# A change to a kernel

A Trainium2 kernel in Tile. Each change is traced through the code before it is run; then its result is given, and at the end why.

## The inputs

From the reference program:

~~~python
D_MODEL = 2048
BATCH = 1
SEQ = 256
DEPTH = 1
PLE_DIM = 256
BLK = 128
EPS = 1e-6
A_HEAD_DIM = 128
A_WIDTH = D_MODEL // 2
A_HEADS = A_WIDTH // A_HEAD_DIM
A_BRANCHES = ((128, 1), (512, 4), (2048, 16))
B_HEAD_DIM = 64
B_WIDTH = D_MODEL - A_WIDTH
B_HEADS = B_WIDTH // B_HEAD_DIM
B_GROUP = 8
B_KV_HEADS = B_HEADS // B_GROUP
B_WINDOW = 128
MIX_WIDTH = A_WIDTH + B_WIDTH
IN_COLS = 3 * A_WIDTH + B_WIDTH + 2 * B_KV_HEADS * B_HEAD_DIM
N_GROUPS = 4
EXPERTS_PER_GROUP = 8
N_EXPERTS = N_GROUPS * EXPERTS_PER_GROUP
TOP_K = 2
D_EXPERT = D_MODEL // 8
kernel_name = "hymba_dilated_sinkswa_hiermoe_ple"
_drawn_inputs = setup_inputs
def setup_inputs(seed: int = 0) -> dict:
    key = jax.random.key(seed)
    ks = jax.random.split(key, 20)
    def nrm(k, shape, scale):
        return jax.random.normal(k, shape, jnp.float32) * scale
    return {
        "x": nrm(ks[0], (BATCH, SEQ, D_MODEL), 1.0),
        "p": nrm(ks[1], (DEPTH, BATCH, SEQ, PLE_DIM), 1.0),
        "w_in": nrm(ks[2], (DEPTH, D_MODEL, IN_COLS), D_MODEL ** -0.5),
        "w_out": nrm(ks[3], (DEPTH, MIX_WIDTH, D_MODEL), MIX_WIDTH ** -0.5),
        "sinks": nrm(ks[4], (DEPTH, B_HEADS), 1.0),
        "g_mix": 1.0 + nrm(ks[5], (DEPTH, D_MODEL), 0.02),
        "g_moe": 1.0 + nrm(ks[6], (DEPTH, D_MODEL), 0.02),
        "g_ple": 1.0 + nrm(ks[7], (DEPTH, D_MODEL), 0.02),
        "g_final": 1.0 + nrm(ks[8], (D_MODEL,), 0.02),
        "w_grp": nrm(ks[9], (DEPTH, D_MODEL, N_GROUPS), D_MODEL ** -0.5),
        "b_grp": nrm(ks[10], (DEPTH, N_GROUPS), 0.01),
        "w_exp": nrm(ks[11], (DEPTH, D_MODEL, N_GROUPS, EXPERTS_PER_GROUP), D_MODEL ** -0.5),
        "b_exp": nrm(ks[12], (DEPTH, N_GROUPS, EXPERTS_PER_GROUP), 0.01),
        "w_gate": nrm(ks[13], (DEPTH, N_EXPERTS, D_MODEL, D_EXPERT), D_MODEL ** -0.5),
        "w_up": nrm(ks[14], (DEPTH, N_EXPERTS, D_MODEL, D_EXPERT), D_MODEL ** -0.5),
        "w_down": nrm(ks[15], (DEPTH, N_EXPERTS, D_EXPERT, D_MODEL), D_EXPERT ** -0.5),
        "w_ple": nrm(ks[16], (DEPTH, PLE_DIM, D_MODEL), PLE_DIM ** -0.5),
        "w_ple_gate": nrm(ks[17], (DEPTH, D_MODEL, D_MODEL), D_MODEL ** -0.5),
    }
def setup_inputs(seed=0):
    import zlib
    import numpy as np
    out = dict(_drawn_inputs(seed))
    spreads = {}
    factors = {'g_ple': 39.959, 'g_final': 8.194, 'b_grp': 5.384, 'b_exp': 4.703}
    for name, (base, spread) in spreads.items():
        noise = np.random.default_rng([zlib.crc32(name.encode()), seed]).standard_normal(out[name].shape)
        drawn = base * np.exp(spread * noise) if base else spread * noise
        out[name] = __import__('jax').numpy.asarray(drawn.astype(out[name].dtype))
    for name, factor in factors.items():
        out[name] = (out[name] * factor).astype(out[name].dtype)
    return out
~~~

## The kernel

This version passes the check below. Parts that the changes do not touch are left out, as marked.

~~~python
import math
import numpy as np
import concourse.bass as bass
import concourse.tile as tile
from concourse import bacc, bass_utils, mybir
from concourse._compat import with_exitstack
from concourse.masks import make_identity
F32 = mybir.dt.float32
F32R = mybir.dt.float32r
BF16 = mybir.dt.bfloat16
I32 = mybir.dt.int32
U32 = mybir.dt.uint32
AF = mybir.ActivationFunctionType
ALU = mybir.AluOpType
AX = mybir.AxisListType
PSUM = bass.MemoryType.PSUM
P = 128
S = 256
D = 2048
NT = 2
NC = D // P
IN_COLS = 4352
AH = 8
BH = 16
BP = BH // 2
NG = 4
EPG = 8
NE = NG * EPG
GW = 8
NL = GW + NE
DE = 256
CAP = 32
PLE = 256
EPS = 1e-6
BIG = 1.0e30
DELAYS = (0, 2, 4, 5, 6)
CUT = (0, 0, 0, 4, 6)
W4 = 4
ON_V = (6, 7)
CUT_G = ()
LOOK = 4
SECOND = (0, 1)
BLOCKS = ((0, 512), (512, 512), (1024, 512), (1536, 256), (1792, 256))
CHUNK = [b // P for b, _ in BLOCKS]
WARM = (1, 1)
START = (6, 8)
PACE = ((0,) + (2,) * 7, (0,) + (2,) * 7, (2, 4, 4, 4), (4, 3, 1, 0))
QA, KA, VA, QB, KB = 0, 1024, 2048, 3072, 4096
class Ring:
    def __init__(self, nc):
        self.nc, self.slots, self.turn = nc, [], 0
    def grow(self, pool, n):
        self.slots += [[self.turn + 0.5, pool] for _ in range(n)]
    def tile(self, shape, name, dtype=F32, keep=False):
        self.turn += 1
        slot = min(self.slots, key=lambda s: s[0])
        slot[0] = math.inf if keep else self.turn
        self.last = slot
        return slot[1].tile(shape, dtype, name=name, tag="w")
    def load(self, view, shape, name):
        w = self.tile(shape, name)
        self.nc.sync.dma_start(w, view)
        return w
@with_exitstack
def layer(ctx, tc, T, out):
    nc = tc.nc
    V, A, G, PE = nc.vector, nc.scalar, nc.gpsimd, nc.tensor
    x = T["x"][0]
    w_in = T["w_in"][0]
    w_out = T["w_out"][0]
    const = ctx.enter_context(tc.tile_pool(name="const", bufs=1))
    ident = const.tile([P, P], F32, name="ident")
    ones = const.tile([P, P], F32, name="ones")
    eps = const.tile([P, 1], F32, name="eps")
    iota0 = const.tile([P, NE], F32, name="iota0")
    iota1 = const.tile([P, NE], F32, name="iota1")
    ones_b = const.tile([P, P], BF16, name="ones_b")
    triu_b = const.tile([P, P], BF16, name="triu_b")
    gmoe = const.tile([P, NC], F32, name="gmoe")
    gmoe_r = const.tile([P, NC], F32, name="gmoe_r")
    wcomb = const.tile([P, NT, NE], F32, name="wcomb")
    rank = const.tile([P, NT, NE], F32, name="rank")
    rstd1 = const.tile([P, NT], F32, name="rstd1")
    cnt_i = const.tile([P, 1], I32, name="cnt_i")
    sel = const.tile([P, P], F32, name="sel")
    brt = const.tile([P, NL], F32, name="brt")
    ss4 = const.tile([P, NT, 4], F32, name="ss4")
    hpool = ctx.enter_context(tc.tile_pool(name="hpool", bufs=1))
    h = hpool.tile([P, NT, D], F32, name="h")
    h_flat = h.rearrange("p t d -> p (t d)")
    ring1 = ctx.enter_context(tc.tile_pool(name="ring1", bufs=3))
    ring = Ring(nc)
    ring.grow(ring1, 3)
    pool_mix = tc.tile_pool(name="mix", bufs=1, reuse_waits="tile")
    mix = pool_mix.__enter__()
    mix_hi = mix.tile([P, NC, S], F32R, name="mix_hi")
    mix_lo = mix.tile([P, NC, S], F32R, name="mix_lo")
    gmix = mix.tile([P, NC], F32, name="gmix")
    sink = mix.tile([P, BH], F32, name="sink")
    nsink = mix.tile([P, BH], F32, name="nsink")
    wr = mix.tile([P, NC * NL + 96 - NL], F32, name="wr")
    wr_v = wr[:, 0 : NC * NL].rearrange("p (b c n) -> p b c n", b=4, c=4)
    def rows4(v):
        return v.rearrange("(b p c) -> p b c", b=4, c=4)
    make_identity(nc, ident)
    G.memset(ones, 1.0)
    A.dma_start(gmix.rearrange("p (b c) -> p b c", b=4), rows4(T["g_mix"][0]))
    w_in_v = w_in.rearrange("(b p c) n -> p b c n", b=4, c=4)
    first = [ring.tile([P, 2, 4, 512], "w") for _ in range(2)]
    def load_x(b):
        cs = slice(b * 512, (b + 1) * 512)
        for t in range(NT):
            nc.sync.dma_start(h[:, t, cs], x[t * P : (t + 1) * P, cs])
    for b in range(4):
        load_x(b)
        nc.sync.dma_start(first[b // 2][:, b % 2], w_in_v[:, b, :, QB : QB + 512])
    G.dma_start(sink, T["sinks"].to_broadcast([P, BH]))
    G.dma_start(gmoe, T["g_moe"][0].rearrange("(p c) -> p c", c=NC))
    G.dma_start(gmoe_r.rearrange("p (b c) -> p b c", b=4), rows4(T["g_moe"][0]))
    G.dma_start(brt[:, 0:NG], T["b_grp"].to_broadcast([P, NG]))
    G.dma_start(brt[:, GW:NL], T["b_exp"].rearrange("o g e -> o (g e)").to_broadcast([P, NE]))
    V.memset(eps, EPS)
    V.memset(brt[:, NG:GW], -BIG)
    def router_setup():
        G.memset(wr[:, NC * NL :], 0.0)
        G.memset(wr_v[:, :, :, NG:GW], 0.0)
        for b in range(4):
            rows = slice(b * 512, (b + 1) * 512)
            nc.sync.dma_start(wr_v[:, b, :, 0:NG], T["w_grp"][0][rows].rearrange("(p c) g -> p c g", c=4))
            nc.sync.dma_start(wr_v[:, b, :, GW:NL], T["w_exp"][0][rows].rearrange("(p c) g e -> p c (g e)", c=4))
        triu = qkv.tile([P, P], F32, name="triu", tag="bias", bufs=4)
        G.memset(triu, 1.0)
        G.affine_select(triu, triu, [[1, P]], ALU.is_ge, 0.0, base=0, channel_multiplier=-1)
        G.iota(iota0, [[1, NE]], base=0, channel_multiplier=0, allow_small_or_imprecise_dtypes=True)
        G.iota(iota1, [[1, NE]], base=1, channel_multiplier=0, allow_small_or_imprecise_dtypes=True)
        G.memset(sel, 0.0)
        for j in range(4):
            G.affine_select(sel[:, 0:32], sel[:, 0:32], [[1, 32]], ALU.not_equal, 1.0, base=32 * j, channel_multiplier=-1)
        V.tensor_copy(ones_b, ones)
        V.tensor_copy(triu_b, triu)
        wv = wr_v.rearrange("p b c n -> p (b c) n")
        V.tensor_tensor(wv, wv, gmoe_r.unsqueeze(2).to_broadcast([P, NC, NL]), ALU.mult)
    pool_split = tc.tile_pool(name="split", bufs=4, reuse_waits="tile")
    split = pool_split.__enter__()
    pool_qkv = tc.tile_pool(name="qkv", bufs=1, reuse_waits="tile")
    qkv = pool_qkv.__enter__()
    pool_xn = tc.tile_pool(name="xn", bufs=1, side="right", reuse_waits="tile")
    xn = pool_xn.__enter__()
    xn_hi = xn.tile([P, NC, S], F32R, name="xn_hi")
    xn_lo = xn.tile([P, NC, S], F32R, name="xn_lo")
    pool_mm = tc.tile_pool(name="ps_mm", bufs=2, space=PSUM, reuse_waits="tile")
    ps_mm = pool_mm.__enter__()
    pool_at = tc.tile_pool(name="ps_at", bufs=1, space=PSUM, reuse_waits="tile")
    ps_at = pool_at.__enter__()
    dist = qkv.tile([P, 2 * P], F32, name="dist")
    nlc_a = qkv.tile([P, 2 * P], F32, name="nlc_a")
    nlc_b = qkv.tile([P, 2 * P], F32, name="nlc_b")
    def distance_tables():
        di = qkv.tile([P, 2 * P], I32, name="di", tag="bias", bufs=4)
        m4 = qkv.tile([P, 2 * P], I32, name="m4", tag="bias", bufs=4)
        cc = qkv.tile([P, 2 * P], F32, name="cc", tag="bias", bufs=4)
        tmp = qkv.tile([P, 2 * P], F32, name="tmp", tag="bias", bufs=4)
        G.iota(dist, [[-1, 2 * P]], base=P, channel_multiplier=1, allow_small_or_imprecise_dtypes=True)
        G.iota(di, [[-1, 2 * P]], base=P, channel_multiplier=1)
        G.memset(nlc_b, 0.0)
        G.affine_select(nlc_b, nlc_b, [[-1, 2 * P]], ALU.is_ge, BIG, base=P, channel_multiplier=1)
        G.affine_select(nlc_b, nlc_b, [[1, 2 * P]], ALU.is_ge, BIG, base=-1, channel_multiplier=-1)
        V.tensor_scalar(cc, dist, float(P), None, ALU.is_le)
# ... lines 169 to 178 left out
    ssq = mix.tile([P, NT, 4], F32, name="ssq")
    rstd0 = mix.tile([P, NT], F32, name="rstd0")
    rb = qkv.tile([P, S], F32, name="rb")
    def x_block(b):
        h_v = h[:, :, b * 512 : (b + 1) * 512].rearrange("p t (q c) -> p t c q", c=4)
        for c in range(0, 4, 2):
            tp = ps_at.tile([P, 2, S], F32, name="tp", tag="S", bufs=2)
# ... lines 186 to 196 left out
    def x_squares(b):
        for t in range(NT):
            jk = qkv.tile([P, 512], F32, name="jk", tag="tt", bufs=2)
            hb = h[:, t, b * 512 : (b + 1) * 512]
            if t:
                V.tensor_tensor_reduce(jk, hb, hb, 1.0, 0.0, ALU.mult, ALU.add, ssq[:, t, b : b + 1])
            else:
                A.activation(jk, hb, AF.Square, accum_out=ssq[:, t, b : b + 1])
    def input_factor():
        V.tensor_reduce(rstd0, ssq, AX.X, ALU.add)
        A.activation(rstd0, rstd0, AF.Sqrt, bias=eps, scale=1.0 / D)
        V.reciprocal(rstd0, rstd0)
    def input_factor_rows():
        tp = ps_at.tile([P, 2, S], F32, name="tp", tag="S", bufs=2)
        for t in range(NT):
            rc = qkv.tile([P, P], F32, name="rc", tag="bias", bufs=4)
            V.tensor_scalar(rc, ones, rstd0[:, t : t + 1], None, ALU.mult)
            PE.matmul(tp[:, 0, t * P : (t + 1) * P], rc, ident, start=(t == 0), stop=True, skip_group_check=True)
        V.tensor_copy(rb, tp[:, 0, :])
    def split_w(wv, n):
        wh = split.tile([P, 512], F32R, name="wh", tag="wh")
        wl = split.tile([P, 512], F32R, name="wl", tag="wl")
        A.activation(wh[:, :n], wv, AF.Copy)
        V.tensor_tensor(wl[:, :n], wv, wh[:, :n].bitcast(F32), ALU.subtract)
        return wh, wl
    def chunk(ps, c, whl, n, token_major):
        wh, wl = whl
        if token_major:
            for t in range(NT):
# ... lines 226 to 230 left out
                PE.matmul(o, xl, wh[:, :n], start=False, stop=(c == NC - 1), skip_group_check=True)
        else:
            for f in range(n // P):
                o = ps[:, f * S : (f + 1) * S]
                fh = wh[:, f * P : (f + 1) * P]
                fl = wl[:, f * P : (f + 1) * P]
                PE.matmul(o, fh, xn_hi[:, c, :], start=(c == 0 and f % 2 == 0), stop=False, skip_group_check=True)
                PE.matmul(o, fh, xn_lo[:, c, :], start=False, stop=False, skip_group_check=True)
                PE.matmul(o, fl, xn_hi[:, c, :], start=False, stop=(c == NC - 1), skip_group_check=True)
    def load_columns(col, n, b0, nb):
        w = ring.tile([P, nb, 4, n], "w")
        for b in range(nb):
            nc.sync.dma_start(w[:, b], w_in_v[:, b0 + b, :, col : col + n])
        return w
    def projection(col, n, token_major, w=None, ahead=()):
        ps = ps_mm.tile([P, 1024], F32, name="ps", tag="mm")
        nb = 2 if n == 512 else 4
        ahead = list(ahead)
        for b0 in range(0, 4, nb):
            w = w if w is not None and b0 == 0 else load_columns(col, n, b0, nb)
            for k in range(4 * nb):
                whl = ahead.pop(0) if ahead else split_w(w[:, k // 4, k % 4, :], n)
                chunk(ps, 4 * b0 + k, whl, n, token_major)
        return ps
    def scaled(dst, ps, scale):
        n = dst.shape[1]
        V.scalar_tensor_tensor(
            dst, ps, scale, rb.unsqueeze(1).to_broadcast([P, n, S]), ALU.mult, ALU.mult
        )
    kpad = qkv.tile([P, 2, 2, S], F32, name="kpad")
    vb = qkv.tile([P, NT, P], F32, name="vb")
    qb = qkv.tile([P, BP, S], F32, name="qb")
    with tc.manual_schedule():
        ps = ps_mm.tile([P, 1024], F32, name="ps", tag="mm")
        def cut(n):
            return split_w(first[n // 8][:, n // 4 % 2, n % 4, :], 512)
        idle = ps_at.tile([P, 512], F32, name="idle", tag="O")
# ... lines 268 to 274 left out
        for n in range(NC):
            chunk(ps, n, ahead.pop(0), 512, False)
            if n + 3 < NC:
                ahead.append(cut(n + 3))
            else:
                ahead.append(split_w(kv_w[:, 0, n + 3 - NC, :], 256))
            if n in (0, 4, 8):
# ... lines 282 to 293 left out
    vbt = qkv.tile([P, S], F32, name="vbt")
    V.tensor_tensor(vbt, ps[:, S : 2 * S], rb, ALU.mult)
    tp = ps_at.tile([P, 2, S], F32, name="tp", tag="S", bufs=2)
    for t in range(NT):
        PE.transpose(tp[:, 0, t * P : (t + 1) * P], vbt[:, t * P : (t + 1) * P], ident)
    A.copy(vb.rearrange("p t d -> p (t d)"), tp[:, 0, :])
    V.tensor_scalar(nsink, sink, -1.0, None, ALU.mult)
    distance_tables()
    def head_bias(slope, nlc):
        nb = qkv.tile([P, 2 * P], F32, name="nb", tag="bias", bufs=4)
        G.tensor_scalar(nb, dist, slope, None, ALU.mult)
        G.tensor_tensor(nb, nb, nlc, ALU.add)
        return nb
    def normalise(pr, den, n):
        rec = qkv.tile([P, 4], F32, name="rec", tag="rec", bufs=3)
        V.reciprocal(rec[:, : 2 * n], den[:, : 2 * n])
        for i in range(n):
            V.tensor_scalar(pr[:, i, 0:P], pr[:, i, 0:P], rec[:, 2 * i : 2 * i + 1], None, ALU.mult)
            V.tensor_scalar(pr[:, i, P:384], pr[:, i, P:384], rec[:, 2 * i + 1 : 2 * i + 2], None, ALU.mult)
    def masked_exp(tt, pr, i, s0, s1, nb, first, nm, den):
        V.tensor_tensor_reduce(tt[:, i, 0:P], s0, nb[:, P : 2 * P], 1.0, first, ALU.add, ALU.min, nm[:, 2 * i : 2 * i + 1])
        V.tensor_tensor_reduce(tt[:, i, P:384], s1, nb, 1.0, first, ALU.add, ALU.min, nm[:, 2 * i + 1 : 2 * i + 2])
        A.activation(pr[:, i, 0:P], tt[:, i, 0:P], AF.Exp, bias=nm[:, 2 * i : 2 * i + 1], scale=-1.0, accum_out=den[:, 2 * i : 2 * i + 1])
        A.activation(pr[:, i, P:384], tt[:, i, P:384], AF.Exp, bias=nm[:, 2 * i + 1 : 2 * i + 2], scale=-1.0, accum_out=den[:, 2 * i + 1 : 2 * i + 2])
    def probs_t(pr, i):
        tp = ps_at.tile([P, 512], F32, name="tpp", tag="T")
        for b in range(3):
            PE.transpose(tp[:, b * P : (b + 1) * P], pr[:, i, b * P : (b + 1) * P], ident)
        pt = qkv.tile([P, 384], F32, name="pt", tag="pt", bufs=3)
        A.copy(pt, tp[:, 0:384])
        return pt
    def put_mixed(kc, o):
        A.activation(mix_hi[:, kc, :], o, AF.Copy)
        V.tensor_tensor(mix_lo[:, kc, :], o, mix_hi[:, kc, :].bitcast(F32), ALU.subtract)
    def head_a(hd, q, k, v, i):
        s = ps_at.tile([P, 512], F32, name="s", tag="S", bufs=2)
# ... lines 330 to 332 left out
        tt = qkv.tile([P, 2, 384], F32, name="tt", tag="tt", bufs=2)
        nm = qkv.tile([P, 4], F32, name="nm", tag="nm", bufs=3)
        den = qkv.tile([P, 4], F32, name="den", tag="den", bufs=3)
# ... lines 336 to 338 left out
        o = ps_at.tile([P, 512], F32, name="o", tag="O")
# ... lines 340 to 342 left out
    def pair_b(j):
        kv = j // 4
        s0 = ps_at.tile([P, 512], F32, name="s0", tag="S", bufs=2)
        s1 = ps_at.tile([P, 512], F32, name="s1", tag="S", bufs=2)
        PE.matmul(s0[:, 0:S].rearrange("p (i k) -> p i k", i=2), qb[:, j, 0:P], kpad[:, kv, :, 0:P], start=True, stop=True)
        PE.matmul(s1, qb[:, j, P:S], kpad[:, kv].rearrange("p i k -> p (i k)"), start=True, stop=True)
        tt = qkv.tile([P, 2, 384], F32, name="tt", tag="tt", bufs=2)
        nm = qkv.tile([P, 4], F32, name="nm", tag="nm", bufs=3)
        den = qkv.tile([P, 4], F32, name="den", tag="den", bufs=3)
        es = qkv.tile([P, 4], F32, name="es", tag="es", bufs=3)
# ... lines 353 to 363 left out
        o = ps_at.tile([P, 512], F32, name="o", tag="O")
# ... lines 365 to 370 left out
    def proj_fm(col, dst, scale):
        scaled(dst, projection(col, 512, False).rearrange("p (f s) -> p f s", f=4), scale)
    proj_fm(QB + 512, qb[:, 4:8, :], -(64.0 ** -0.5))
    for half in range(2):
        qa = qkv.tile([P, 4, S], F32, name="qa", tag="qa", bufs=2)
        ka = qkv.tile([P, 4, S], F32, name="ka", tag="ka", bufs=2)
        va = qkv.tile([P, NT, 512], F32, name="va", tag="va", bufs=1)
        pairs = iter(range(BP) if half == 0 else ())
        for _, j in zip(range(3), pairs):
            pair_b(j)
# ... lines 381 to 395 left out
    ring.grow(ctx.enter_context(tc.tile_pool(name="ring2", bufs=2, side="right", reuse_waits="tile")), 2)
    pool_qkv.__exit__(None, None, None)
    ring.grow(ctx.enter_context(tc.tile_pool(name="ring3", bufs=3, side="right", reuse_waits="tile")), 3)
    lg = ps_at.tile([P, 512], F32, name="lg", tag="O")
    work = tc.tile_pool(name="work", bufs=1, reuse_waits="tile")
    wk = work.__enter__()
    w_out_v = w_out.rearrange("(k p) n -> p k n", p=P)
    for cb in range(4):
        ps = ps_mm.tile([P, 1024], F32, name="ps", tag="mm")
# ... lines 405 to 416 left out
        for t in range(NT):
# ... lines 418 to 420 left out
            tp = ps_at.tile([P, 4, P], F32, name="tp", tag="S", bufs=2)
            for c in range(4):
                PE.transpose(tp[:, c, :], hb_v[:, c, :], ident)
            jk = ps_at.tile([P, 512], F32, name="jk", tag="T")
            if t:
                V.tensor_tensor_reduce(jk, hb, hb, 1.0, 0.0, ALU.mult, ALU.add, ss4[:, t, cb : cb + 1])
            else:
                A.activation(jk, hb, AF.Square, accum_out=ss4[:, t, cb : cb + 1])
            ht = wk.tile([P, 4, P], F32, name="ht", tag="ht", bufs=3)
            A.copy(ht, tp)
            for c in range(4):
                PE.matmul(
                    lg[:, t * 96 : (t + 1) * 96], ht[:, c, :], wr[:, (4 * cb + c) * NL : (4 * cb + c) * NL + 96],
                    start=(cb == 0 and c == 0 and t == 0), stop=(cb == 3 and c == 3), skip_group_check=True,
                )
        if cb == 2:
# ... lines 437 to 440 left out
    ha = ctx.enter_context(tc.tile_pool(name="hacc", bufs=1, reuse_waits="tile"))
    hid_all = ha.tile([P, NE, 2, CAP], F32, name="hid_all")
    acc = [ha.tile([P, NT, 512], F32, name="acc0")]
    ring.grow(ctx.enter_context(tc.tile_pool(name="ring4", bufs=2, reuse_waits="tile")), 2)
    pool_exs = tc.tile_pool(name="exs", bufs=1, reuse_waits="tile")
    exs = pool_exs.__enter__()
    pool_ex = tc.tile_pool(name="ex", bufs=1, reuse_waits="tile")
    exq = pool_ex.__enter__()
    ss = const.tile([P, NT], F32, name="ss")
    V.tensor_reduce(ss, ss4, AX.X, ALU.add)
    A.activation(rstd1, ss, AF.Sqrt, bias=eps, scale=1.0 / D)
    V.reciprocal(rstd1, rstd1)
    spare = hid_all[:, 8:16].rearrange("p e c r -> p (e c r)")
    L = spare[:, 0 : NT * NL].rearrange("p (t n) -> p t n", t=NT)
# ... lines 455 to 458 left out
    gix = const.tile([P, NT, 8], U32, name="gix")
    eix = const.tile([P, NT, 8], U32, name="eix")
    ohg = const.tile([P, NT, NG], F32, name="ohg")
    M = const.tile([P, NT, NE], BF16, name="M")
# ... lines 463 to 467 left out
    psk = ctx.enter_context(tc.tile_pool(name="ps_ks", bufs=1, space=PSUM, reuse_waits="tile"))
    pool_pe = tc.tile_pool(name="ps_ex", bufs=2, space=PSUM, reuse_waits="tile")
    pse = pool_pe.__enter__()
    def busy(v, n):
        idle = psk.tile([P, 512], F32, name="idle", tag="tp")
        for _ in range(n):
            PE.matmul(idle[0:32, :], v, h[:, 0, 0:512], start=True, stop=True)
# ... lines 475 to 496 left out
    cu = psk.tile([P, 512], F32, name="cu", tag="dn")
# ... lines 498 to 500 left out
    pg = const.tile([P, NT], F32, name="pg")
    ngm = const.tile([P, NT], F32, name="ngm")
    w1 = const.tile([P, NT], F32, name="w1")
    w2 = const.tile([P, NT], F32, name="w2")
    ex = const.tile([P, NT], F32, name="ex")
    cmax = const.tile([P, 1], F32, name="cmax")
# ... lines 507 to 531 left out
    def spread(v, t, g):
        return v[:, t, 4 * g : 4 * g + 4].unsqueeze(2).to_broadcast([P, 4, CAP])
    def take(steps, n):
        for _ in zip(range(n), steps):
            pass
    agenda = []
    clock = [0]
    def gather(g, xg):
        gr = exq.tile([P, NT, P], F32, name="gr", tag="gr")
        for t in range(NT):
            V.tensor_tensor(gr[:, t, :].rearrange("p (e r) -> p e r", e=4), spread(rank, t, g), io4, ALU.is_equal)
            V.tensor_scalar(gr[:, t, :], gr[:, t, :], rstd1[:, t : t + 1], None, ALU.mult)
        for c in range(0, NC, 4):
            px = pse.tile([P, 4, P], F32, name="px", tag="px")
            for k in range(4):
                for t in range(NT):
                    PE.matmul(px[:, k, :], h_v[:, t, c + k, :], gr[:, t, :], start=(k == 0 and t == 0), stop=(t == 1), skip_group_check=True)
            V.tensor_tensor(xg[:, c : c + 4, :], px, gmoe[:, c : c + 4].unsqueeze(2).to_broadcast([P, 4, P]), ALU.mult)
            yield
    def gather_first(xg):
        gr = exs.tile([P, NT, CAP], F32, name="gr0", tag="pw")
        rows = acc[0][:, 1, :]
        ps = pse.tile([P, 512], F32, name="px0", tag="px")
        tp = pse.tile([P, 4, P], F32, name="px1", tag="px")
# ... lines 556 to 563 left out
        ps_v, rows_v = (v.rearrange("p (q c) -> p c q", c=4) for v in (ps, rows))
        A.copy(rows_v[:, 0:2, :], ps_v[:, 0:2, :])
        V.tensor_copy(rows_v[:, 2:4, :], ps_v[:, 2:4, :])
        for c in range(4):
# ... lines 568 to 575 left out
    def load_expert(e):
        ws = []
        for name, v in (("wg", w_gate[e]), ("wu", w_up[e])):
            w = ring.tile([P, NC, DE], name)
            if e:
                nc.sync.dma_start(w, v.rearrange("(p c) f -> p c f", c=NC))
            else:
                nc.sync.dma_start(w.rearrange("p (b c) f -> p b c f", b=4), v.rearrange("(b p c) f -> p b c f", b=4, c=4))
            ws.append(w)
        return ws
    def hidden(e, xg):
        q = e % 4
        ws = load_expert(e)
        gu = pse.tile([P, 2, DE], F32, name="gu", tag="gu")
        gs = exq.tile([P, 2, DE], F32, name="gs", tag="gs")
        gt = psk.tile([P, 4, P], F32, name="gt", tag="tp")
        for k, i in [(k, i) for k in range(2) for i in range(4)]:
            for j in range(4):
                c = 4 * i + j if e else 4 * j + i
                PE.matmul(
                    gu[32 * j : 32 * j + 32, k, :], xg[:, c, 32 * q : 32 * q + 32] if e else xg[:, i, j, :], ws[k][:, c, :],
                    start=(i == 0 and k == 0), stop=(i == 3), skip_group_check=True,
                )
            if i == 3:
                if k:
                    V.tensor_copy(gs[:, k, :], gu[:, k, :])
                else:
                    A.copy(gs[:, k, :], gu[:, k, :])
            yield
        for k in range(2):
            for c in range(2):
                PE.matmul(
                    gt[:, 2 * k + c, :], gs[:, k, :].rearrange("p (q c) -> p c q", c=2)[:, c, :], sel,
                    start=(k == 0 and c == 0), stop=True, skip_group_check=True,
                )
        hid = hid_all[:, e]
        A.activation(hid, gt[:, 0:2, 0:CAP], AF.Silu)
        V.tensor_tensor(hid, gt[:, 2:4, 0:CAP], hid, ALU.mult)
    def load_down(g, b):
        w = ring.tile([P, 2, 4, 512], "wd")
        for c in range(2):
            nc.sync.dma_start(
                w[:, c], w_down[4 * g : 4 * g + 4].rearrange("e (p c) d -> c p e d", c=2)[c, :, :, 512 * b : 512 * b + 512]
            )
        return w
    def place_weights(g, gw):
        for t in range(NT):
            gv = gw[:, t, :].rearrange("p (e r) -> p e r", e=4)
            V.tensor_tensor(gv, spread(rank, t, g), io4, ALU.is_equal)
            V.tensor_tensor(gv, gv, spread(wcomb, t, g), ALU.mult)
        return gw
    def places(g, pw):
        gw = place_weights(g, exs.tile([P, NT, P], F32, name="gw", tag="gw"))
        tp = psk.tile([P, 512], F32, name="tpw", tag="tp")
        for t in range(NT):
            PE.transpose(tp[:, t * P : (t + 1) * P], gw[:, t, :], ident)
        A.copy(pw, tp[:, 0:S])
    def products(dn, g, wd):
        for c in range(2):
            for q in range(4):
                PE.matmul(
                    dn[32 * q : 32 * q + 32, :], hid_all[:, 4 * g + q, c, :], wd[:, c, q, :],
                    start=(c == 0), stop=(c == 1),
                )
    def down(g, wd, y):
        dn = psk.tile([P, 512], F32, name="dn", tag="dn")
        products(dn, g, wd)
        A.copy(y, dn)
    def spread_rows(g, b, y, pw):
        for t in range(NT):
            sc = psk.tile([P, 512], F32, name="sc", tag="sc", bufs=2)
            PE.matmul(sc, pw[:, t * P : (t + 1) * P], y, start=True, stop=True)
            a = acc[b][:, t, :]
            V.tensor_tensor(a, h[:, t, 0:512] if g == 0 and b == 0 else a, sc, ALU.add)
    def overflow():
        wov = hid_all[:, NE - 1].rearrange("p t e -> p t e")
        V.tensor_scalar(wov, rank, float(CAP), None, ALU.is_gt)
        V.tensor_tensor(wov, wov, wcomb, ALU.mult)
        for t in range(NT):
            mt = exq.tile([P, NC, P], F32, name="mt", tag="xg")
            for c in range(NC):
                px = pse.tile([P, P], F32, name="pxm", tag="px")
                sc = exs.tile([P, P], F32, name="scm", tag="gw")
# ... lines 659 to 661 left out
            with tc.For_i(0, NE, 1) as i:
                we = w1[:, 0:1]
                V.tensor_copy(we, wov[:, t, bass.ds(i, 1)])
                gu = pse.tile([P, 2, DE], F32, name="guf", tag="gu")
                for c in range(0, NC, 2):
                    for k, src in enumerate((w_gate, w_up)):
                        w = exs.tile([P, 2, DE], F32, name="wf", tag="y")
# ... lines 669 to 671 left out
                hf = exq.tile([P, DE], F32, name="hf", tag="gr")
# ... lines 673 to 675 left out
                tp = psk.tile([P, 512], F32, name="tpf", tag="tp")
                for c in range(2):
                    PE.transpose(tp[:, c * P : (c + 1) * P], hf.rearrange("p (q c) -> p c q", c=2)[:, c, :], ident)
                hft = exs.tile([P, 2, P], F32, name="hft", tag="gw")
                V.tensor_copy(hft.rearrange("p c t -> p (c t)"), tp[:, 0:S])
                for j in range(8):
                    wd = exs.tile([P, 2, DE], F32, name="wdf", tag="y")
                    nc.sync.dma_start(wd, w_down[bass.ds(i, 1)].rearrange("o (p c) d -> p (o c) d", c=2)[:, :, DE * j : DE * j + DE])
                    sc = psk.tile([P, 512], F32, name="scf", tag="sc", bufs=2)
                    for c in range(2):
                        PE.matmul(sc[:, 0:DE], hft[:, c, :], wd[:, c, :], start=(c == 0), stop=(c == 1))
                    hb = acc[j // 2][:, t, DE * (j % 2) : DE * (j % 2) + DE]
                    V.tensor_tensor(hb, hb, sc[:, 0:DE], ALU.add)
    def embedding():
        pin = late[:, D : 2 * D - 512].rearrange("p (t d) -> p t d", t=NT)[:, :, 0:PLE]
        pt = late[:, 2 * D - 512 :].rearrange("p (c t) -> p c t", c=2)
        wple = ring.tile([P, 2, D], "wple", keep=True)
        slot = ring.last
        nc.sync.dma_start(pin, T["p"][0, 0].rearrange("(t q) d -> q t d", q=P))
        nc.sync.dma_start(wple, T["w_ple"][0].rearrange("(q c) n -> q c n", c=2))
        pin_v = pin.rearrange("p t (q c) -> p t c q", c=2)
        px = psk.tile([P, 2, S], F32, name="pxp", tag="sc", bufs=2)
        for c in range(2):
            for t in range(NT):
                PE.transpose(px[:, c, t * P : (t + 1) * P], pin_v[:, t, c, :], ident)
        A.copy(pt, px)
        for n in range(8):
            t, j = n % 2, n // 2
            sc = psk.tile([P, 512], F32, name="scp", tag="sc", bufs=2)
            for c in range(2):
                PE.matmul(sc, pt[:, c, t * P : (t + 1) * P], wple[:, c, 512 * j : 512 * j + 512], start=(c == 0), stop=(c == 1))
            A.copy(emb[:, j // 2, t, 512 * (j % 2) : 512 * (j % 2) + 512], sc)
            if n == 7:
                slot[0] = ring.turn
            yield
    def load_gain():
        for (base, n), first in zip(BLOCKS, CHUNK):
            c = n // P
            G.dma_start(gple[:, first : first + c], T["g_ple"][0][base : base + n].rearrange("(p c) -> p c", c=c))
    for g in range(n_groups):
        if g == n_groups - 1:
            rest = ring.tile([P, 4, NT, 512], "acc", keep=True)
# ... lines 718 to 723 left out
        xg = exq.tile([P, NC, P], F32, name="xg", tag="xg")
# ... lines 725 to 730 left out
        if g == 2:
            late = ring.tile([P, 2 * D], "late", keep=True)
            emb = ring.tile([P, 2, NT, 1024], "emb", keep=True)
            blocks = embedding()
            load_gain()
        for q in range(4):
            if g or q:
                take(hidden(4 * g + q, xg), 9)
            if g in (2, 3):
                next(blocks)
        wd = load_down(g, 0)
        if g == 0:
            weights()
        pw = exs.tile([P, S], F32, name="pw", tag="pw")
        places(g, pw)
        y = exs.tile([P, 512], F32, name="y", tag="y")
        down(g, wd, y)
        spread_rows(g, 0, y, pw)
    pool_pe.__exit__(None, None, None)
    pool_ex.__exit__(None, None, None)
    pool_exs.__exit__(None, None, None)
    fin = ctx.enter_context(tc.tile_pool(name="fin", bufs=1, reuse_waits="tile"))
    split = ctx.enter_context(tc.tile_pool(name="split2", bufs=3, reuse_waits="tile"))
    psf = ctx.enter_context(tc.tile_pool(name="ps_fin", bufs=2, space=PSUM, reuse_waits="tile"))
    n_hi = ring.tile([P, NC, S], "n_hi", F32R, True)
    n_lo = ring.tile([P, NC, S], "n_lo", F32R, True)
    gfin = late[:, 0:D]
    z = h
    ss4 = fin.tile([P, NT, 4], F32, name="ss4f")
    ss5 = fin.tile([P, NT, len(BLOCKS)], F32, name="ss5")
    rstd2 = fin.tile([P, NT], F32, name="rstd2")
    def block(b):
        base, n = BLOCKS[b]
        return acc[base // 512][:, :, base % 512 : base % 512 + n]
    def operand(b):
        chunks = BLOCKS[b][1] // P
        a_v = block(b).rearrange("p t (q c) -> p t c q", c=chunks)
        for c in range(0, chunks, 2):
            tp = psk.tile([P, 2, S], F32, name="tpn", tag=("tp", "sc")[c // 2], bufs=1 + c // 2)
# ... lines 770 to 781 left out
    def squares(b):
        for t in range(NT):
            jk = split.tile([P, 512], F32, name="jk", tag="wl")
            A.activation(jk[:, : BLOCKS[b][1]], block(b)[:, t, :], AF.Square, accum_out=ss5[:, t, b : b + 1])
    def load_gate(b, part):
        base, n = BLOCKS[b]
        chunks = n // P
        width = 4096 // chunks
        rows = T["w_ple_gate"][0][base : base + n].rearrange("(q c) n -> q c n", c=chunks)
        w = ring.tile([P, chunks, width], "wpg", F32, True)
        slot = ring.last
        if b == len(BLOCKS) - 1:
            for cb in range(4):
                nc.sync.dma_start(w[:, :, cols(cb)], rows[:, :, cols(cb)])
            return w, slot
        for c in range(0, chunks, chunks // 2):
            cs = slice(c, c + chunks // 2)
            nc.sync.dma_start(w[:, cs], rows[:, cs, part * width : (part + 1) * width])
        return w, slot
    def gate_part(o, t, n, whl, start, stop):
        nh = n_hi[:, n, t * P : (t + 1) * P]
        nl = n_lo[:, n, t * P : (t + 1) * P]
        PE.matmul(o, nh, whl[0], start=start, stop=False, skip_group_check=True)
        PE.matmul(o, nh, whl[1], start=False, stop=False, skip_group_check=True)
        PE.matmul(o, nl, whl[0], start=False, stop=stop, skip_group_check=True)
    def cols(cb):
        return slice(cb * 512, (cb + 1) * 512)
    def cuts():
        for b in range(len(BLOCKS) - 1):
            chunks = BLOCKS[b][1] // P
            for part in range(chunks // 2):
                w, slot = load_gate(b, part)
                for n in range(8):
                    i, k = n // chunks, n % chunks
                    if b == len(BLOCKS) - 2:
                        i = (i + 2) % 4
                    whl = split_w(w[:, k, 512 * i : 512 * i + 512], 512)
# ... lines 819 to 821 left out
    def last_cuts(w):
        w_hi = ring.tile([P, 8, 512], "w_hi", F32R, True)
        w_lo = ring.tile([P, 8, 512], "w_lo", F32R, True)
        for n in range(8):
            wv = w[:, n % 2, 512 * (n // 2) : 512 * (n // 2) + 512]
            A.activation(w_hi[:, n, :], wv, AF.Copy)
            (G if n in CUT_G else V).tensor_tensor(w_lo[:, n, :], wv, w_hi[:, n, :].bitcast(F32), ALU.subtract)
            yield w_hi[:, n, :], w_lo[:, n, :]
    class Ahead:
        def __init__(self, pieces, n):
            self.pieces, self.n, self.ready = pieces, n, []
        def look(self, n):
            while len(self.ready) < n:
                p = next(self.pieces, None)
                if p is None:
                    break
                self.ready.append(p)
        def next(self):
            self.look(self.n + 1)
            return self.ready.pop(0)
    def gate(pieces):
        for b in range(len(BLOCKS) - 1):
            chunks = BLOCKS[b][1] // P
            for cb in range(4) if b < len(BLOCKS) - 2 else (2, 3, 0, 1):
                ps = psf.tile([P, 1024], F32, name="ps", tag="mm")
                for k in range(chunks):
                    whl = pieces.next()
                    for t in range(NT):
                        gate_part(ps[:, t * 512 : (t + 1) * 512], t, CHUNK[b] + k, whl, k == 0, k == chunks - 1)
                    if k == chunks - 1:
                        zb = z[:, :, cols(cb)]
                        pv = ps.rearrange("p (t n) -> p t n", t=NT)
                        if b:
                            if b == len(BLOCKS) - 2 and cb < 2:
                                held_ps[cb] = pv
                                zb = (pv, zb)
                            else:
                                zb = (zb, zb)
                            V.tensor_tensor(zb[0], pv, zb[1], ALU.add)
                        else:
                            A.copy(zb, pv)
                    yield
    def at(delay, f):
        agenda.append((clock[0] + delay, len(agenda), f))
    def tick(n):
        clock[0] += n
        for due in sorted(a for a in agenda if 0 <= a[0] <= clock[0]):
            due[2]()
            agenda[due[1]] = (-1, due[1], None)
    def factor(dst, ss, n):
        V.tensor_reduce(dst, ss, AX.X, ALU.add)
        V.tensor_scalar(dst, dst, 1.0 / D, EPS, ALU.mult, ALU.add)
        G.tensor_tensor(dst, dst, mhalf, ALU.pow)
    def finish(t, cb, ps):
        i = 4 * t + cb
        sg = late[:, D + 512 * (i % 4) : D + 512 * (i % 4) + 512]
        eb = emb[:, cb // 2, t, 512 * (cb % 2) : 512 * (cb % 2) + 512]
        a = acc[cb][:, t, :]
        E = V if i in ON_V else G
        d = DELAYS
        at(d[0], lambda: A.activation(sg, ps, AF.Sigmoid, scale=rstd2[:, t : t + 1]))
        at(d[1 if E is V else 0], lambda: E.tensor_tensor(sg, sg, eb, ALU.mult))
        at(d[2], lambda: V.tensor_tensor(a, a, sg, ALU.add))
        at(d[3], lambda: A.activation(sg, a, AF.Square, accum_out=ss4[:, t, cb : cb + 1]))
        if cb == 3:
            at(d[4], lambda: finish_rows(t))
    def finish_rows(t):
        r = fin.tile([P, 1], F32, name="r", tag="r", bufs=2)
        factor(r, ss4[:, t, :], 1)
        for cb in range(4):
            o = z[:, t, cols(cb)]
            V.scalar_tensor_tensor(o, acc[cb][:, t, :], r, gfin[:, cols(cb)], ALU.mult, ALU.mult)
            nc.sync.dma_start(out[t * P : (t + 1) * P, cols(cb)], o)
    def last_operand(t, tp):
        a_v = block(4)[:, t, :].rearrange("p (q c) -> p c q", c=2)
        for k in range(2):
            PE.transpose(tp[:, t, k, :], a_v[:, k, :], ident)
        ts = slice(t * P, (t + 1) * P)
        for k in range(2):
            n = CHUNK[4] + k
            A.activation(n_hi[:, n, ts], tp[:, t, k, :], AF.Copy, scale=gple[:, n : n + 1])
        for k in range(2):
            n = CHUNK[4] + k
            V.scalar_tensor_tensor(
                n_lo[:, n, ts], tp[:, t, k, :], gple[:, n : n + 1], n_hi[:, n, ts].bitcast(F32), ALU.mult, ALU.subtract
            )
        jk = split.tile([P, 512], F32, name="jk", tag="wl")
        A.activation(jk[:, : BLOCKS[4][1]], block(4)[:, t, :], AF.Square, accum_out=ss5[:, t, 4:5])
        factor(rstd2[:, t : t + 1], ss5[:, t, :], 1)
    def bank(t, cb, tag):
        ps = psk.tile([P, 512], F32, name="ps", tag=tag, bufs=2 if tag == "sc" else 1)
        PE.matmul(ps, n_hi[0:1, 0, 0:P], n_hi[0:1, 0:2, :].rearrange("p c t -> p (c t)"), start=True, stop=True)
        A.copy(ps, z[:, t, cols(cb)])
        return ps
    nc.sync.dma_start(late[0:1, D:], T["g_final"].unsqueeze(0))
    for j in range(4):
        tp = psk.tile([P, 512], F32, name="tpg", tag="sc", bufs=2)
        PE.matmul(tp, ones[0:1, :], late[0:1, D + 512 * j : D + 512 * j + 512], start=True, stop=True)
        A.copy(gfin[:, 512 * j : 512 * j + 512], tp)
    A.activation(rstd2[:, 0:1], eps, AF.Sigmoid)
    wrow = brt[:, NC : NC + n_groups]
    mhalf = brt[:, NC + n_groups : NC + n_groups + 1]
    G.memset(mhalf, -0.5)
    held_ps = {}
    held = [v[:, 12:16, :][:, g % 4, :] for v in (n_hi, n_lo) for g in range(4)]
    pw_all = {g: late[:, D + 256 * i : D + 256 * i + 256] for i, g in enumerate((0, 1, 4, 5))}
    y_all = late[:, D + 1024 : D + 1536]
    def whole(gs, b):
        return b == len(BLOCKS) - 1 and gs[0] in pw_all
    y_hi = fin.tile([P, 512], F32R, name="y_hi")
    y_lo = fin.tile([P, 512], F32R, name="y_lo")
    def weigh(g):
        gw = place_weights(g, late[:, D + 1536 : D + 1792].rearrange("p (t q) -> p t q", t=NT))
        yield
        tp = psk.tile([P, 512], F32, name="tpw", tag="sc", bufs=2)
        for t in range(NT):
            PE.transpose(tp[:, t * P : (t + 1) * P], gw[:, t, :], ident)
        V.tensor_reduce(wrow[:, g : g + 1], tp[:, 0:S], AX.X, ALU.add)
        V.tensor_scalar(held[g], tp[:, 0:S], 0.0, None, ALU.is_gt)
        if g in pw_all:
            A.copy(pw_all[g], tp[:, 0:S])
        yield
    def load_rows(gs, b):
        base, n = BLOCKS[b]
        w = ring.tile([P, 2, 4 * len(gs), n], "wd")
        for c in range(2):
            nc.sync.dma_start(
                w[:, c],
                w_down[4 * gs[0] : 4 * gs[-1] + 4].rearrange("e (p c) d -> c p e d", c=2)[c, :, :, base : base + n],
            )
        return w
    def down_rows(gs, b, wd, tag):
        n = BLOCKS[b][1]
        dn = psk.tile([P, 512], F32, name="dn", tag=tag)
        parts = [slice(n * j, n * j + n) for j in range(len(gs))]
        for j, g in enumerate(gs):
            products(dn[:, parts[j]], g, wd[:, :, 4 * j : 4 * j + 4, :])
        if whole(gs, b):
            A.copy(y_all, dn)
            return
        for part, g in zip(parts, gs):
            w = wrow[:, g : g + 1]
            A.activation(y_hi[:, part], dn[:, part], AF.Copy, scale=w)
            V.scalar_tensor_tensor(y_lo[:, part], dn[:, part], w, y_hi[:, part].bitcast(F32), ALU.mult, ALU.subtract)
    def add_rows(gs, b, final=False):
        n = BLOCKS[b][1]
        ab = block(b)
        for t in range(0, NT, 512 // n):
            sc = psk.tile([P, 512], F32, name="sc", tag="sc", bufs=2)
            ts = range(t, t + 512 // n)
            for i, u in enumerate(ts):
                o = sc[:, n * i : n * i + n]
                terms = [
                    (rows, y, n * j)
                    for j, g in enumerate(gs)
                    for rows, y in (((pw_all[g], y_all),) if whole(gs, b) else ((held[g], y_hi), (held[g], y_lo)))
                ]
                for j, (rows, y, lo) in enumerate(terms):
                    PE.matmul(
                        o, rows[:, u * P : (u + 1) * P], y[:, lo : lo + n],
                        start=(j == 0), stop=(j == len(terms) - 1), skip_group_check=True,
                    )
            if final:
                for i in range(NT):
                    V.tensor_tensor(ab[:, i, :], ab[:, i, :], sc[:, n * i : n * i + n], ALU.add)
                return
            a = ab[:, t : t + 512 // n, :]
            V.tensor_tensor(a, a, sc.rearrange("p (t n) -> p t n", n=n), ALU.add)
    take(weigh(0), 2)
    with tc.manual_schedule():
        pieces = Ahead(cuts(), 2)
        steps = gate(pieces)
        for b in range(1, len(BLOCKS)):
            op = operand(b - 1)
            if b < 3:
                units = [(g,) for g in range(n_groups)]
            else:
                units = [(g, g + 1) for g in ((0, 2, 4, 6) if b == 3 else (2, 6, 0, 4))]
            for u, gs in enumerate(units):
                if b == 4 and u == W4:
                    last = Ahead(last_cuts(load_gate(4, 0)[0]), 0)
                wd = load_rows(gs, b)
                if b == 4 and u == 3 and W4 == 4:
                    last = Ahead(last_cuts(load_gate(4, 0)[0]), 0)
                if b == 1 and u < 7:
                    nxt = weigh(u + 1)
                    take(nxt, 1)
                if b == 4 and u == 3:
                    take(steps, 99)
                    bank_a = bank(0, 2, "dn")
                    bank_b = bank(0, 3, "sc")
                    last.look(CUT[3])
                down_rows(gs, b, wd, ("dn", "tp")[u % 2])
                if u == 0:
                    for _ in range(2):
                        take(op, 1)
                        take(steps, b > 1)
                take(steps, PACE[b - 1][u])
                if u == 1:
                    squares(b - 1)
                if b == 4 and W4 <= u < 3:
                    last.look(CUT[u])
                if b == 1 and u < 7:
                    take(nxt, 1)
                add_rows(gs, b, b == 4 and u == 3)
        last.look(CUT[4])
        tp = psk.tile([P, NT, 2, P], F32, name="tpn", tag="tp")
        last_operand(0, tp)
        banks = {(0, 2): bank_a, (0, 3): bank_b}
        for t in range(NT):
            for cb in range(4):
                if t == 0:
                    last.look(min(8, 2 * cb + LOOK))
                if (t, cb) == SECOND:
                    last_operand(1, tp)
                if (t, cb) == (0, 3):
                    banks[1, 2] = bank(1, 2, "sc")
                if (t, cb) == (1, 1):
                    banks[1, 3] = bank(1, 3, "dn")
                ps = held_ps[cb][:, t, :] if cb < 2 else banks[t, cb]
                for k in range(2):
                    gate_part(ps, t, 14 + k, last.ready[2 * cb + k], False, k == 1)
                    tick(1)
                finish(t, cb, ps)
        tick(99)
NAMES = (
    "x", "p", "w_in", "w_out", "sinks", "g_mix", "g_moe", "g_ple", "g_final", "w_grp", "b_grp",
    "w_exp", "b_exp", "w_gate", "w_up", "w_down", "w_ple", "w_ple_gate",
)
def kernel(**inputs):
    arrays = {f"in_{n}_dram": np.ascontiguousarray(inputs[n]) for n in NAMES}
    nc = bacc.Bacc("TRN2", target_bir_lowering=False, num_devices=1)
    T = {
        n: nc.dram_tensor(f"in_{n}_dram", arrays[f"in_{n}_dram"].shape, F32, kind="ExternalInput").ap()
        for n in NAMES
    }
    out = nc.dram_tensor("out_0_dram", (1, S, D), F32, kind="ExternalOutput").ap()
    with tile.TileContext(nc) as tc:
        layer(tc, T, out[0])
    r = bass_utils.run_bass_kernel_spmd(nc, [arrays], core_ids=[0])
    return r.results[0]["out_0_dram"]
~~~

## The check

Each version is built for the chip and then run in the instruction-level simulator with its race detector on. The run must end, and the outputs must be finite and agree with the reference within bounds. A version can fail by a data race, a semaphore race, a deadlock, NaN or inf, wrong values, a read of memory that it has not written, or a refusal by the build. The simulator fills memory that was never written with NaN and refuses most reads of bytes that still belong to an earlier tile. Tile gives a tile its slot at its first write; tiles of one tag take their slots in the order in which the code first writes them, while other ready work may be reordered; a deadlock over slots is found when the kernel is built. The race detector takes semaphore waits and drains, with what follows from them, as order. Queue order serves between TensorE's matmuls and transposes, except in the row-tile case below; on another engine it does not order a compute instruction's write after an earlier compute instruction's read, whatever the distance. It also counts as data races, when nothing orders them, two engines on one PSUM bank and 32-partition quadrant, reads included; two matmuls from different row tiles of one tiling mode into one bank and quadrant; and two Pool instructions in which different Q7 cores both read or both write the same 16 partitions, the cores being counted from each operand's start partition. A wait on an engine's compute instruction covers its earlier compute instructions. Most reads of SBUF or PSUM bytes last written under another tensor's name are refused, padding included.

## Change 1, to the kernel above

~~~diff
--- before.py
+++ after.py
@@ -34,8 +34,9 @@
 EPS = 1e-6
 BIG = 1.0e30
 DELAYS = (0, 2, 4, 5, 6)
-CUT = (0, 0, 0, 4, 6)
-W4 = 4
+CUT = (2, 6)
+UNITS = (((0, 1), (2, 3), (4, 5), (6, 7)), ((2, 3), (6, 7), (0, 1), (4,), (5,)))
+W4 = 5
 ON_V = (6, 7)
 CUT_G = ()
 LOOK = 4
@@ -44,7 +45,7 @@
 CHUNK = [b // P for b, _ in BLOCKS]
 WARM = (1, 1)
 START = (6, 8)
-PACE = ((0,) + (2,) * 7, (0,) + (2,) * 7, (2, 4, 4, 4), (4, 3, 1, 0))
+PACE = ((0,) + (2,) * 7, (0,) + (2,) * 7, (2, 4, 4, 4), (4, 3, 1, 0, 0))
 QA, KA, VA, QB, KB = 0, 1024, 2048, 3072, 4096
 class Ring:
     def __init__(self, nc):
@@ -957,7 +958,7 @@
         for j, g in enumerate(gs):
             products(dn[:, parts[j]], g, wd[:, :, 4 * j : 4 * j + 4, :])
         if whole(gs, b):
-            A.copy(y_all, dn)
+            A.copy(y_all[:, : n * len(gs)], dn[:, : n * len(gs)])
             return
         for part, g in zip(parts, gs):
             w = wrow[:, g : g + 1]
@@ -996,21 +997,22 @@
             if b < 3:
                 units = [(g,) for g in range(n_groups)]
             else:
-                units = [(g, g + 1) for g in ((0, 2, 4, 6) if b == 3 else (2, 6, 0, 4))]
+                units = UNITS[b - 3]
             for u, gs in enumerate(units):
                 if b == 4 and u == W4:
                     last = Ahead(last_cuts(load_gate(4, 0)[0]), 0)
+                final = b == 4 and u == len(units) - 1
                 wd = load_rows(gs, b)
-                if b == 4 and u == 3 and W4 == 4:
+                if final and W4 == len(units):
                     last = Ahead(last_cuts(load_gate(4, 0)[0]), 0)
                 if b == 1 and u < 7:
                     nxt = weigh(u + 1)
                     take(nxt, 1)
-                if b == 4 and u == 3:
+                if final:
                     take(steps, 99)
                     bank_a = bank(0, 2, "dn")
                     bank_b = bank(0, 3, "sc")
-                    last.look(CUT[3])
+                    last.look(CUT[0])
                 down_rows(gs, b, wd, ("dn", "tp")[u % 2])
                 if u == 0:
                     for _ in range(2):
@@ -1019,12 +1021,10 @@
                 take(steps, PACE[b - 1][u])
                 if u == 1:
                     squares(b - 1)
-                if b == 4 and W4 <= u < 3:
-                    last.look(CUT[u])
                 if b == 1 and u < 7:
                     take(nxt, 1)
-                add_rows(gs, b, b == 4 and u == 3)
-        last.look(CUT[4])
+                add_rows(gs, b, final)
+        last.look(CUT[1])
         tp = psk.tile([P, NT, 2, P], F32, name="tpn", tag="tp")
         last_operand(0, tp)
         banks = {(0, 2): bank_a, (0, 3): bank_b}
~~~

### Trace

1. Hunks in order.
- Constants: `CUT` becomes (2, 6), `UNITS` is new, `W4` becomes 5. Touches look counts, unit lists and ring order.
- `PACE[3]` gains a fifth entry, 0.
- `down_rows`: the copy to `y_all` narrows to `n * len(gs)` columns. Touches `late[:, D+1024:...]` and psk tags "dn"/"tp".
- `units = UNITS[b - 3]`: b=3 is unchanged; b=4 becomes (2,3), (6,7), (0,1), (4,), (5,).
- `final` replaces `u == 3`. It governs `load_gate(4,0)`, `bank_a` ("dn"), `bank_b` ("sc"), `last.look` and `add_rows`.
- The `W4 <= u < 3` look is removed; the trailing look uses `CUT[1]`.

2. Indices. `W4 == len(units)` is 5 == 5 at b=4, so the gate load follows `load_rows` at u=4, and `u == W4` never fires. `PACE[3]` has five entries for five units. The removed branch read `4 <= u < 3` and emitted nothing, so no waits go with it. `CUT[0]`, `CUT[1]` are in range; six pieces exist before `last.look(min(8, 2*cb + LOOK))` as before.

3. Single-group units at b=4, n=256.
- `load_rows((4,),4)`: tile [P,2,4,256], experts 16:20; for (5,) experts 20:24.
- `parts` = [0:256]; `products` writes `dn[:, 0:256]` on all four quadrants, each with `start=(c == 0)`.
- `whole` holds because 4 and 5 are keys of `pw_all`. The copy reads 256 written columns. For (0,1) it still copies 512.
- `add_rows`: t=0 only, ts = 0,1; one term, `y_all[:, 0:256]`, start and stop on the same matmul. The second start clears bits in the bank, but columns 0:256 are complete and keep their data.
- u=3 adds through the rearranged `sc`; u=4 uses the per-row adds. All eight groups are added once. Values close.

4. Gate step pacing at b=4. Total steps: 16 + 16 + 16 + 8 = 56. Taken at b=2: 2+14 = 16; at b=3: 2+14 = 16; that covers gate blocks 0 and 1. At b=4: u=0 takes 2+4, u=1 takes 3, u=2 takes 1, u=3 takes 0, total 10 of block 2's 16. `take(steps, 99)` at u=4 runs the other 6 and block 3's 8. `operand(3)` ran at u=0, so chunks 12, 13 are written first. `held` occupies chunks 12:16 of `n_hi` (g 0..3) and `n_lo` (g 4..7); b=4 reads `held[2,3,6,7]`, chunks 14 and 15, which `last_operand` overwrites only later. The order is unaltered.

5. PSUM tags in the final unit. psk has "dn" (1 slot), "tp" (1 slot), "sc" (2 slots). The tag for `down_rows` is `("dn", "tp")[u % 2]`. Before the change the final unit was u=3, tag "tp", clear of `bank_a = bank(0, 2, "dn")`. Now the final unit is u=4, and 4 % 2 = 0 gives "dn". Question: can both tiles have the one "dn" slot in turn?

6. Tag "dn" at b=4, in written order:
- u=0 `dn`, released after the `y_hi`/`y_lo` reads.
- u=2 `dn`, released after `A.copy(y_all...)`.
- u=4 `bank_a`: `psk.tile(..., tag=tag, bufs=2 if tag == "sc" else 1)`, first written by the `PE.matmul(ps, n_hi[0:1, 0, 0:P], ...)` in `bank`, then by `A.copy(ps, z[:, 0, cols(2)])`.
- u=4 `dn`: `psk.tile([P, 512], F32, name="dn", tag=tag)` in the pool with `bufs=1`, first written by `products`.

`bank_a` is written first in the code, so it takes the slot first, and the u=4 `dn` needs its release.

7. Accessors of `bank_a`. `banks[(0,2)] = bank_a`. At (t,cb) = (0,2): `gate_part(ps, 0, 14 + k, ...)` accumulates into it, reading `n_hi[:, 14+k, 0:P]` and `n_lo`, and `finish` reads it with `A.activation(sg, ps, AF.Sigmoid, scale=rstd2[:, 0:1])`. Release depends on all of these.

8. What those accessors need. `n_hi[:, 14:16, 0:P]` and `rstd2[:, 0:1]` are written in `last_operand(0, tp)`, which transposes and squares `block(4)[:, 0, :]`. That block's last write is `V.tensor_tensor(ab[:, i, :], ab[:, i, :], sc[...], ALU.add)` in the final `add_rows`. `sc` comes from matmuls reading `y_all`, which `A.copy(y_all[:, :256], dn[:, :256])` fills from the u=4 `dn`.

The chain: `dn` first write waits for release of `bank_a`; release waits for `gate_part` and the sigmoid at (0,2); those wait for `last_operand(0)`; that waits for the final add; the add waits for `y_all`; `y_all` waits for `dn`. The cycle is closed on true data dependencies, so no reordering breaks it. No printed line raises "dn" to two slots.

9. Would a different first-write order help? Tiles of one tag are first written in code order, and `bank(0, 2, "dn")` stands above `down_rows`. The order is fixed on every schedule, and slot deadlocks are found at build.

10. Tag "sc". `bank_b` holds one slot; the final `add_rows` takes one `sc` in the other, freed by u=3's add. `bank(1,2,"sc")` reuses it after the final adds. Two slots suffice. Tag "tp": u=3 `dn` is released after its copy, then `tpn` takes it; no conflict.

11. Ring. One extra `wd` tile appears at u=3, 2·4·256·4 = 8 KiB, below the 16 KiB tiles already under tag "w", so no space growth. Each `wd` is read only by its own `products`. Which slots are kept depends on the slot release in `cuts`, whose lines are left out; no finding is drawn from them. `last.look(2)` writes `w_hi`/`w_lo` pieces 0, 1 from the gate tile loaded just above, so its reads are written first.

12. `y_all` reuse across u=2, 3, 4: each copy overwrites columns that the previous `add_rows` matmuls read; Tile tracks that write-after-read on `late`. No unwritten columns are read.

13. Weighing. Shapes, indices and values in steps 2 to 4 hold. The one fault is the parity shift: five units put the final `down_rows` on tag "dn", whose single slot `bank_a` holds until work that depends on that same `dn` tile. It is certain on every schedule and arises at build, before any simulated race or value error. The forecast is a deadlock over the "dn" slot, found when the kernel is built.

Verdict before the run: it deadlocks (chance of passing: 3 in 100).

### Result

The version deadlocked.

~~~text
DeadlockException: Deadlock detected!
Tile dn_7968 (needed by I-7969, InstMatmult from kernel.py::637) is waiting for a slot of tag 'dn' (without tag= or offset=, a tile's tag is its name) of pool 'ps_ks' (bufs=1); all of that tag's slots are held by ps_7956.
If the tiles on a line above must be live at the same time, raise bufs= for their tag or give some of them another tag.
  line 1059, in kernel: with tile.TileContext(nc) as tc:
~~~

## Trying a fix

Step 8 already found this fault. `dn_7968` is the u=4 `dn`, requested in pool `ps_ks`, tag 'dn', `bufs=1`; holder `ps_7956` is `bank_a`. The final unit must use a bank that `bank_a` does not hold: tag "tp", as before the change.

~~~diff
--- before.py
+++ after.py
@@ -1014,5 +1014,5 @@
                     bank_b = bank(0, 3, "sc")
                     last.look(CUT[0])
-                down_rows(gs, b, wd, ("dn", "tp")[u % 2])
+                down_rows(gs, b, wd, "tp" if final else ("dn", "tp")[u % 2])
                 if u == 0:
                     for _ in range(2):
~~~

The final `dn` now waits only for the u=3 `dn`, which `A.copy` into `y_all` releases before the banks are written, so the cycle is gone. `tpn` takes "tp" after the final copy. No PSUM slot is added. The remaining risk is the ring: the extra `wd` shifts which slots the gate tile, `w_hi` and `w_lo` take, and the left-out slot release lines matter there. The message lists no tile waiting for tag "w", which makes that unlikely. Chance of passing: 88 in 100.

The patched version passed the check.

The run confirms that moving the last unit's tile to "tp" ends the deadlock and that the ring order is sound in the simulator; the patched version was not run on a chip. The patch cures the fault for the check and keeps all of the change. It gives up alternating banks between u=3 and u=4. "must use a bank" is too strong: writing `bank_a` below `down_rows` is another place to mend, untested.

## Why change 1 failed

Tag "dn" of pool `ps_ks` has one slot, so its tiles cannot be live together: a later one gets it only after every use of the one written first. With the first writes kept in code order, no reordering of other work helps when one of those uses needs the later tile's data.

In the passing kernel the same lines were safe because the last unit was u=3, which gave "tp".

On a chip. The build stops while the instructions are being ordered, so no program exists and nothing reaches a chip.

The trace in hindsight. Step 5 decided it (4 % 2 = 0 gives "dn"), and step 8 closed the cycle that the message reports.

Step 4 miscounts by omitting b=1, where `PACE[0]` takes 14 steps. "covers gate blocks 0 and 1", "10 of block 2's 16" and "runs the other 6 and block 3's 8" are false. The running totals are 14, 30, 46, then 52, 55, 56 at u=0, 1, 2 of b=4, so `take(steps, 99)` finds none left.

Step 12's "each copy" is false for u=2, whose copy is the first into `y_all`; the `add_rows` before it reads `y_hi` and `y_lo`. It holds for u=3 and u=4.

Step 4's claim that `operand(3)` writes chunks 12 and 13 rested on left-out lines. Step 11's open ring doubt is settled for the simulator: the patched version keeps that ring order and passes.

To carry over. When a change alters which tag a tile takes, through a loop index or otherwise, work the tag out anew. Check that the tag's slots are not all held by tiles that are written earlier and freed only by work that needs the new tile.
